# A change to a kernel

A Trainium2 kernel in Tile. Each change is traced through the code before it is run; then its result is given, and at the end why.

## The inputs

From the reference program:

~~~python
D_MODEL = 1024
BATCH = 1
SEQ = 1024
DEPTH = 2
GRID_W = 64
CTX_LEN = 256
HEAD_DIM = 64
N_Q_HEADS = 8
N_KV_HEADS = 2
Q_GROUP = N_Q_HEADS // N_KV_HEADS
ATTN_WIDTH = N_Q_HEADS * HEAD_DIM
KV_WIDTH = N_KV_HEADS * HEAD_DIM
CHUNK = 128
N_SG_GROUPS = 4
SG_WIDTH = D_MODEL - ATTN_WIDTH
SG_GROUP_DIM = SG_WIDTH // N_SG_GROUPS
IN_WIDTH = ATTN_WIDTH + 2 * KV_WIDTH + 2 * SG_WIDTH
Q_BLOCK = 128
ROPE_THETA = 10000.0
AXIS_ROPE_DIM = HEAD_DIM // 2
CONV_WIDTH = 31
D_FF = ((8 * D_MODEL // 3 + 255) // 256) * 256
N_EVEN = (DEPTH + 1) // 2
N_ODD = DEPTH // 2
EPS = 1e-6
kernel_name = "hybrid_attn_sgmlp_conformer_dit"
_first_inputs = setup_inputs
_narrow_inputs = setup_inputs
~~~

The reference program's inputs, by name, type and shape:

~~~text
x: float32 [1, 1024, 1024]
c: float32 [1, 1024]
ctx: float32 [1, 256, 1024]
c_ctx: float32 [1024]
w_mod: float32 [2, 1024, 6144]
b_mod: float32 [2, 6144]
g_mix: float32 [2, 1024]
g_ffn: float32 [2, 1024]
w_ffn_in: float32 [2, 1024, 5632]
w_ffn_out: float32 [2, 2816, 1024]
w_in: float32 [1, 1024, 1792]
q_gain: float32 [1, 64]
k_gain: float32 [1, 64]
w_sp: float32 [1, 4, 128, 128]
b_sp: float32 [1, 4, 128]
w_out: float32 [1, 1024, 1024]
w_pw1: float32 [1, 1024, 2048]
b_pw1: float32 [1, 2048]
w_dw: float32 [1, 31, 1024]
b_dw: float32 [1, 1024]
ln_g: float32 [1, 1024]
ln_b: float32 [1, 1024]
w_pw2: float32 [1, 1024, 1024]
b_pw2: float32 [1, 1024]
g_final: float32 [1024]
~~~

## The kernel

This version passes the check below.

~~~python
from collections import deque
from contextlib import ExitStack
from itertools import chain
import numpy as np
import concourse.bass as bass
import concourse.tile as tile
from concourse import mybir
from concourse.masks import make_identity
from concourse._compat import with_exitstack
F32 = mybir.dt.float32
F32R = mybir.dt.float32r
AF = mybir.ActivationFunctionType
ALU = mybir.AluOpType
AX = mybir.AxisListType
P = 128
D = 1024
KD = D // P
SEQ = 1024
HALF = 512
NA = 496
NB = SEQ - NA
CTX = 256
NQ = 8
HD = 64
D_FF = 2816
NFF = D_FF // P
NCH = NFF // 2
NKT = (CTX + SEQ) // P
TAPS = 31
PAD = TAPS // 2
EPS = 1e-6
C_C2 = 0
C_BMOD = 16
C_GMIX = C_BMOD + 96
C_GFFN = C_GMIX + 16
C_BPW1 = C_GFFN + 16
C_BPW2 = C_BPW1 + 16
C_BDW = C_BPW2 + 8
C_LNG = C_BDW + 8
C_LNB = C_LNG + 8
C_GFIN = C_LNB + 8
C_WDW = C_GFIN + 8
NCOL = C_WDW + 8 * TAPS
MARK = None
class _InOrder:
    def __init__(self, tc, engine):
        self.tc, self.engine, self.pinned = tc, engine, False
    def __getattr__(self, name):
        op = getattr(self.engine, name)
        def call(*a, **k):
            ins = op(*a, **k)
            return self.tc.keep_in_program_order(ins) if self.pinned else ins
        return call
@with_exitstack
def hybrid_kernel(
    ctx: ExitStack,
    tc: tile.TileContext,
    xT: bass.AP,
    ctxT: bass.AP,
    pcol: bass.AP,
    gains: bass.AP,
    bsp: bass.AP,
    rope: bass.AP,
    wspT: bass.AP,
    wm_a: bass.AP,
    wm_b: bass.AP,
    w_in: bass.AP,
    w_out: bass.AP,
    ffn_in: bass.AP,
    ffn_out: bass.AP,
    pw1: bass.AP,
    pw2: bass.AP,
    outT: bass.AP,
):
    nc = tc.nc
    PS = bass.MemoryType.PSUM
    dve = _InOrder(tc, nc.vector)
    def mark(x):
        if MARK is not None:
            ins = nc.cur_bb.bb.instructions
            MARK.append((x, ins[-1].name if ins else ''))
    const = ctx.enter_context(tc.tile_pool(name="const", bufs=1))
    small = ctx.enter_context(tc.tile_pool(name="small", bufs=2))
    hpool = ctx.enter_context(tc.tile_pool(name="hpool", bufs=16))
    npool = ctx.enter_context(tc.tile_pool(name="npool", bufs=3))
    xpool = ctx.enter_context(tc.tile_pool(name="xpool", bufs=2))
    blkp = ctx.enter_context(tc.tile_pool(name="blkp", bufs=18))
    wpool = ctx.enter_context(tc.tile_pool(name="wpool", bufs=4))
    rawp = ctx.enter_context(tc.tile_pool(name="rawp", bufs=3))
    pa = ctx.enter_context(tc.tile_pool(name="pa", bufs=6, space=PS))
    pcn = ctx.enter_context(tc.tile_pool(name="pcn", bufs=2, space=PS))
    def htile(name="h", n=HALF):
        return hpool.tile([P, NB], F32, name=name, tag="h")[:, 0:n]
    def ntile(n=HALF, name="n"):
        return npool.tile([P, HALF], F32, name=name, tag="n")[:, 0:n]
    def xtile(n=HALF, name="x"):
        return xpool.tile([P, NB], F32, name=name, tag="x")[:, 0:n]
    def blk(name="blk", dtype=F32R, n=HALF):
        return blkp.tile([P, 2, NB], dtype, name=name, tag="blk")[:, :, 0:n]
    def psa(n=HALF, name="psa"):
        return pa.tile([P, HALF], F32, name=name, tag="a")[:, 0:n]
    def psc(n=HALF, name="psc"):
        return pcn.tile([P, HALF], F32, name=name, tag="c")[:, 0:n]
    def sm(n, tag):
        pool = small if tag in ("nv", "nr", "adr") else small1
        return pool.tile([P, n], F32, name=tag, tag=tag)
    def split(dst_hi, dst_lo, src):
        nc.scalar.activation(dst_hi, src, AF.Copy)
        dve.tensor_tensor(out=dst_lo, in0=src, in1=dst_hi.bitcast(F32), op=ALU.subtract)
    def copy_pool(dst, src):
        nc.gpsimd.tensor_scalar(out=dst, in0=src, scalar1=1.0, scalar2=1.0, op0=ALU.mult, op1=ALU.mult)
    pc = const.tile([P, NCOL], F32, name="pc")
    nc.sync.dma_start(out=pc, in_=pcol)
    ident = const.tile([P, P], F32, name="ident")
    make_identity(nc, ident)
    ones = const.tile([P, P], F32, name="ones")
    dve.memset(ones, 1.0)
    onesd = const.tile([P, P], F32, name="onesd")
    dve.memset(onesd, 1.0 / D)
    mhalf = const.tile([P, 1], F32, name="mhalf")
    dve.memset(mhalf, -0.5)
    mod = const.tile([P, 96], F32, name="mod")
    modc = const.tile([P, 16], F32, name="modc")
    gp = const.tile([P, 40], F32, name="gp")
    SH1, SC1, GT1, SH2, SC2, GT2 = 0, 8, 16, 24, 32, 40
    M1 = 48
    def col(c, n=1):
        return pc[:, c:c + n]
    def rsqrt_small(v, n, tag):
        r = sm(n, tag)
        nc.gpsimd.tensor_tensor(out=r, in0=v, in1=mhalf.broadcast_to([P, n]), op=ALU.pow)
        return r
    def load_raw(src):
        t = rawp.tile([P, 1024], F32, name="raw", tag="raw")
        nc.sync.dma_start(out=t, in_=src)
        return t
    def load_unit(src):
        return [load_raw(src[:, j * 1024:(j + 1) * 1024]) for j in range(2)]
    def split_unit(raws):
        out = []
        for raw in raws:
            w = wpool.tile([P, 2, 1024], F32R, name="w", tag="w")
            split(w[:, 0, :], w[:, 1, :], raw)
            out.append(w)
        return out
    def prep(src):
        return split_unit(load_unit(src))
    wqueue = deque()
    wready = deque()
    def next_w():
        if not wready:
            wready.append(prep(wqueue.popleft()))
        w = wready.popleft()
        if wqueue:
            wready.append(prep(wqueue.popleft()))
        return w
    def w_rhs(w, k, c0=0, c1=256):
        t = w[k // 4]
        o = (k % 4) * 256
        return t[:, 0, o + c0:o + c1], t[:, 1, o + c0:o + c1]
    def mm3(ps, pairs):
        n = len(pairs) * 3
        i = 0
        for lh, ll, rh, rl in pairs:
            for a, b in ((lh, rh), (lh, rl), (ll, rh)):
                nc.tensor.matmul(out=ps, lhsT=a, rhs=b, start=(i == 0), stop=(i == n - 1))
                i += 1
    def col_sums(out, a):
        nc.tensor.matmul(out=out, lhsT=a, rhs=ones[:, 0:1], start=True, stop=True)
    def rstd_bcast(s, n, scale):
        at = [min(o, n - P) for o in range(0, n, P)]
        nj = len(at)
        ps = psc(nj, "ps_v")
        for j, o in enumerate(at):
            col_sums(ps[:, j:j + 1], s[:, o:o + P])
        v = sm(nj, "nv")
        dve.tensor_scalar(out=v, in0=ps, scalar1=scale, scalar2=EPS, op0=ALU.mult, op1=ALU.add)
        r = rsqrt_small(v, nj, "nr")
        rb = psc(n, "rb")
        for j, o in enumerate(at):
            nc.tensor.matmul(out=rb[:, o:o + P], lhsT=r[:, j:j + 1].broadcast_to([P, P]), rhs=ident, start=True, stop=True)
        return rb
    def sumsq(tiles, n, alloc=ntile, eng=None):
        s = None
        for t in tiles:
            q = alloc(n, "sq")
            nc.scalar.activation(q, t, AF.Square)
            if s is None:
                s = q
            else:
                (eng or dve).tensor_tensor(out=s, in0=s, in1=q, op=ALU.add)
        return s
    xm = [None, None]
    def new_xm(half):
        xm[half] = [blk("xm") for _ in range(KD)]
    def norm_mod_out(tiles, rb, inplace, g, b, outs):
        for k, t in enumerate(tiles):
            y = t if inplace else ntile(t.shape[-1], "xh")
            hi, lo = outs(k)
            gk, bk = g[:, k:k + 1], b[:, k:k + 1]
            dve.scalar_tensor_tensor(out=y, in0=t, scalar=gk, in1=rb, op0=ALU.mult, op1=ALU.mult)
            nc.scalar.activation(hi, y, AF.Identity, bias=bk)
            dve.scalar_tensor_tensor(out=lo, in0=y, scalar=bk, in1=hi.bitcast(F32), op0=ALU.add, op1=ALU.subtract)
    def norm_xm(half, tiles, g, b, cs=slice(0, HALF), inplace=False):
        n = cs.stop - cs.start
        rb = rstd_bcast(sumsq(tiles, n), n, 1.0 / D)
        norm_mod_out(tiles, rb, inplace, gp[:, g:g + KD], mod[:, b:b + KD], lambda k: (xm[half][k][:, 0, cs], xm[half][k][:, 1, cs]))
    def load_pairs(half, k0, n):
        out = []
        for k in range(k0, k0 + n):
            if k % 2 == 0:
                t = blk("xp", F32)
            nc.sync.dma_start(out=t[:, k % 2, :], in_=xT[half, k])
            out.append(t[:, k % 2, :])
        return out
    STAGES = (("u", 0), ("q", 0), ("q", 1), ("u", 1), ("v", 0), ("v", 1))
    H1 = 5
    XO = (1, 3)
    s2 = const.tile([P, 16], F32, name="s2")
    nc.scalar.activation(s2, col(C_C2, 16), AF.Silu)
    s2v = s2.rearrange("p (k two) -> p k two", two=2)
    mps = [psa(name="mps") for _ in range(3)]
    macc = [xtile(name="macc") for _ in range(2)]
    def weighted_add(acc, w, cs, first):
        if first:
            dve.tensor_scalar(out=acc, in0=w, scalar1=cs, scalar2=None, op0=ALU.mult)
        else:
            dve.scalar_tensor_tensor(out=acc, in0=w, scalar=cs, in1=acc, op0=ALU.mult, op1=ALU.add)
    def square_sum(s, t, n, alloc=ntile):
        q = alloc(n, "sq")
        nc.scalar.activation(q, t, AF.Square)
        if s is None:
            return q
        dve.tensor_tensor(out=s, in0=s, in1=q, op=ALU.add)
        return s
    def hats(ks):
        for t in xA[ks]:
            dve.tensor_tensor(out=t, in0=t, in1=rbA, op=ALU.mult)
    PN = True
    dve.pinned = PN
    xA = []
    sA = None
    for k in range(KD):
        if k < 4:
            ws = []
            for i in range(2):
                t = blk("wma", F32)
                nc.sync.dma_start(out=t, in_=wm_a[k][:, i * 1024:(i + 1) * 1024].rearrange("p (a b) -> p a b", a=2))
                ws += [t[:, 0, :], t[:, 1, :]]
        else:
            t = wpool.tile([P, 2048], F32, name="wma", tag="w")
            nc.sync.dma_start(out=t, in_=wm_a[k])
            ws = [t[:, j * 512:(j + 1) * 512] for j in range(4)]
        if k in XO:
            xA += load_pairs(0, 4 * XO.index(k), 4)
        if k == 5:
            wqueue.append(w_in[2])
            wqueue.extend(w_in[{"q": 0, "u": 3, "v": 5}[kind] + g] for kind, g in STAGES)
            wqueue.extend(w_out[g] for _ in range(2) for g in range(4))
        for j in range(3):
            nc.tensor.matmul(out=mps[j][0:2, :], lhsT=s2v[:, k, :], rhs=ws[j], start=(k == 0), stop=(k == KD - 1))
        for e in range(2):
            weighted_add(macc[e], ws[3], s2v[:, k, e:e + 1], k == 0)
        if 3 <= k < 7:
            for t in xA[2 * (k - 3):2 * (k - 2)]:
                sA = square_sum(sA, t, HALF)
        if k == 6:
            rbA = rstd_bcast(sA, HALF, 1.0 / D)
            hats(slice(0, H1))
    mcol = psc(32, "mcol")
    for i in range(4):
        for e in range(2):
            col_sums(mcol[:, 24 + 2 * i + e:25 + 2 * i + e], macc[e][:, i * P:(i + 1) * P])
    hats(slice(H1, KD))
    wready.append(prep(wqueue.popleft()))
    xc = []
    for j in range(2):
        t = blk("xc", F32)
        nc.sync.dma_start(out=t, in_=ctxT[j])
        xc.append(t)
    xhC = [xc[k // 4][:, (k // 2) % 2, (k % 2) * CTX:(k % 2 + 1) * CTX] for k in range(KD)]
    xB = load_pairs(1, 0, KD)
    def gscale(dst, sc, g):
        return dve.scalar_tensor_tensor(out=gp[:, dst:dst + 8], in0=sc, scalar=1.0, in1=col(g, 8),
                                              op0=ALU.add, op1=ALU.mult)
    mrow = []
    for j in range(3):
        t = htile("mrow")
        nc.scalar.activation(t[0:2, :], mps[j][0:2, :], AF.Copy)
        mrow.append(t)
    for i in range(12):
        nc.tensor.transpose(mcol[:, 2 * i:2 * i + 2], mrow[i // 4][0:2, (i % 4) * P:(i % 4 + 1) * P], ident[0:2, 0:2])
    mcv = mcol.rearrange("p (i two) -> p i two", two=2)
    dve.tensor_tensor(out=mod[:, 0:16], in0=mcv[:, :, 0], in1=col(C_BMOD, 16), op=ALU.add)
    gscale(0, mod[:, 8:16], C_GMIX)
    adaln_acc = {}
    def adaln_group(g):
        acc = xtile(name="acc")
        for k in range(KD):
            if g < 8:
                w = ntile(name="wmb")
                nc.sync.dma_start(out=w, in_=wm_b[g, k // 4][:, (k % 4) * 512:(k % 4 + 1) * 512])
            elif k % 2 == 0:
                w2 = load_raw(wm_b[g, k // 4][:, (k % 4) * 512:(k % 4 + 2) * 512])
                w = w2[:, 0:512]
            else:
                w = w2[:, 512:1024]
            weighted_add(acc, w, s2v[:, k, 0:1], k == 0)
        adaln_acc[g] = acc
    def adaln_finish(g):
        acc = adaln_acc.pop(g)
        ps = psc(name="adps")
        for j in range(4):
            nc.tensor.transpose(ps[:, j * P:(j + 1) * P], acc[:, j * P:(j + 1) * P], ident)
        o = 16 + 4 * g
        t = sm(4, "adr")
        dve.tensor_reduce(out=t, in_=ps.rearrange("p (j q) -> p j q", q=P), axis=AX.X, op=ALU.add)
        dve.tensor_tensor(out=mod[:, o:o + 4], in0=t, in1=col(C_BMOD + o, 4), op=ALU.add)
    adaln_at = [0]
    LOW = 0
    def adaln_to(end):
        while adaln_at[0] < min(end, 10):
            g = adaln_at[0]
            if g > 1:
                adaln_finish(g - 2)
            if g < 8:
                with tc.high_priority(offset=LOW):
                    adaln_group(g)
            adaln_at[0] += 1
    p1 = ExitStack()
    kvpool = p1.enter_context(tc.tile_pool(name="kvpool", bufs=1))
    tpool = p1.enter_context(tc.tile_pool(name="tpool", bufs=6))
    small1 = p1.enter_context(tc.tile_pool(name="small1", bufs=2))
    def ttile(n, name="t"):
        return tpool.tile([P, 256], F32, name=name, tag="t")[:, 0:n]
    kst1 = kvpool.tile([P, 2, NKT * P], F32R, name="kst1")
    kst2 = kvpool.tile([P, 2, NKT * P], F32R, name="kst2")
    v1 = kvpool.tile([P, NKT * 2, P], F32R, name="v1")
    v2 = kvpool.tile([P, NKT * 2, HD], F32R, name="v2")
    gt = htile("gt")
    nc.sync.dma_start(out=gt[:, 0:256], in_=gains.partition_broadcast(P))
    rt = []
    for i in range(2):
        t = htile("rt")
        nc.sync.dma_start(out=t, in_=rope[i])
        rt.append(t)
    def table(i, g):
        t = htile("tab")
        nc.gpsimd.tensor_tensor(out=t.rearrange("p (t d) -> p t d", d=HD),
                                in0=rt[i].rearrange("p (t d) -> p t d", d=HD),
                                in1=gt[:, g * HD:(g + 1) * HD].unsqueeze(1).broadcast_to([P, 8, HD]), op=ALU.mult)
        return t
    mark("xmA")
    BE = 0
    PK = 0
    SB = ntile
    new_xm(0)
    act = _InOrder(tc, nc.scalar)
    act.pinned = True
    def shift(k):
        g, b, xh = gp[:, k:k + 1], mod[:, SH1 + k:SH1 + k + 1], xA[k]
        if k % 2:
            dve.tensor_scalar(out=xh, in0=xh, scalar1=g, scalar2=b, op0=ALU.mult, op1=ALU.add)
        else:
            act.activation(xh, xh, AF.Identity, bias=b, scale=g)
    def parts(k):
        t = xm[0][k]
        act.activation(t[:, 0, :], xA[k], AF.Copy)
        dve.tensor_tensor(out=t[:, 1, :], in0=xA[k], in1=t[:, 0, :].bitcast(F32), op=ALU.subtract)
    shift(1)
    for k in range(0, KD, 2):
        shift(k)
        if k + 3 < KD:
            shift(k + 3)
        parts(k + 1)
        parts(k)
    dve.tensor_tensor(out=modc, in0=mcv[:, :, 1], in1=col(C_BMOD, 16), op=ALU.add)
    gscale(8, modc[:, 8:16], C_GMIX)
    kC, kS, qC, qS = table(0, 2), table(1, 3), table(0, 0), table(1, 1)
    xcm = [blk("xcm") for _ in range(4)]
    def xc_dst(k):
        b = xcm[k // 2]
        sl = slice((k % 2) * CTX, (k % 2 + 1) * CTX)
        return b[:, 0, sl], b[:, 1, sl]
    def norm_b():
        new_xm(1)
        norm_mod_out(xB, rbB, True, gp[:, 0:KD], mod[:, SH1:SH1 + KD], lambda k: (xm[1][k][:, 0, 0:HALF], xm[1][k][:, 1, 0:HALF]))
    rbC = rstd_bcast(sumsq(xhC, CTX), CTX, 1.0 / D)
    rbB = rstd_bcast(sumsq(xB, HALF, SB), HALF, 1.0 / D)
    norm_mod_out(xhC, rbC, True, gp[:, 8:16], modc[:, 0:8], xc_dst)
    if BE:
        norm_b()
    def lat(k, tt):
        b = xm[tt // 4][k]
        sl = slice((tt % 4) * P, (tt % 4 + 1) * P)
        return b[:, 0, sl], b[:, 1, sl]
    def head_norm(ps, nh, sq):
        n = nh * HD
        nc.scalar.activation(sq, ps, AF.Square)
        ss = sm(nh, "ss")
        dve.tensor_reduce(out=ss, in_=sq.rearrange("p (h d) -> p h d", d=HD), axis=AX.X, op=ALU.add)
        v = sm(nh, "hv")
        dve.tensor_scalar(out=v, in0=ss, scalar1=1.0 / HD, scalar2=EPS, op0=ALU.mult, op1=ALU.add)
        r = rsqrt_small(v, nh, "hr")
        qn = ttile(n, "qn")
        for h in range(nh):
            hs = slice(h * HD, (h + 1) * HD)
            nc.scalar.activation(qn[:, hs], ps[:, hs], AF.Copy, scale=r[:, h:h + 1])
        return qn
    def rotate(qn, nh, tC, tS, tt, out):
        cb = tC[:, tt * HD:(tt + 1) * HD].unsqueeze(1).broadcast_to([P, nh, HD])
        sb = tS[:, tt * HD:(tt + 1) * HD].rearrange("p (a two e) -> p a two e", two=2, e=16)
        qv = qn.rearrange("p (h a two e) -> p h a two e", a=2, two=2, e=16)
        tv = out.rearrange("p (h a two e) -> p h a two e", a=2, two=2, e=16)
        for i in range(2):
            nc.gpsimd.tensor_tensor(out=tv[:, :, :, i, :], in0=qv[:, :, :, 1 - i, :],
                                    in1=sb[:, :, i, :].unsqueeze(1).broadcast_to([P, nh, 2, 16]), op=ALU.mult)
        q3 = qn.rearrange("p (h d) -> p h d", d=HD)
        dve.tensor_tensor(out=q3, in0=q3, in1=cb, op=ALU.mult)
        dve.tensor_tensor(out=out, in0=qn, in1=out, op=ALU.add)
    later = deque()
    def flush(n=0):
        while len(later) > n:
            later.popleft()()
    ktps = {}
    def kv_tile(kt):
        ps = psa(256, "kvps")
        if kt < 2:
            pairs = [(*(a[:, kt * P:(kt + 1) * P] for a in xc_dst(k)), *w_rhs(wkv, k)) for k in range(KD)]
        else:
            pairs = [(*lat(k, kt - 2), *w_rhs(wkv, k)) for k in range(KD)]
        mm3(ps, pairs)
        for j in range(2):
            split(v1[:, kt * 2 + j, 0:HD], v2[:, kt * 2 + j, :], ps[:, 128 + j * HD:128 + (j + 1) * HD])
        kr = ttile(128, "kr")
        kn = head_norm(ps[:, 0:128], 2, kr)
        if kt < 2:
            dve.tensor_tensor(out=kr.rearrange("p (h d) -> p h d", d=HD),
                                    in0=kn.rearrange("p (h d) -> p h d", d=HD),
                                    in1=gt[:, 2 * HD:3 * HD].unsqueeze(1).broadcast_to([P, 2, HD]), op=ALU.mult)
        else:
            rotate(kn, 2, kC, kS, kt - 2, kr)
        def turn():
            kts = (0, 1) if kt < 2 else (2, 3, 4, 5) if kt < 6 else (6, 7, 8, 9)
            pos = kt - kts[0]
            n = len(kts) * P
            if pos == 0:
                ktps[kts] = psc(n, "ktp")
            ktp = ktps[kts]
            nc.tensor.transpose(ktp[:, pos * P:(pos + 1) * P], kr, ident)
            if kt != kts[-1]:
                return
            o = kts[0] * P
            for j in range(2):
                src = ktp[j * HD:(j + 1) * HD, :]
                hi = kst1[0:HD, j, o:o + n]
                split(hi, kst1[HD:P, j, o:o + n], src)
                nc.gpsimd.tensor_scalar(out=kst2[0:HD, j, o:o + n], in0=hi.bitcast(F32), scalar1=1.0, scalar2=1.0,
                                        op0=ALU.mult, op1=ALU.mult)
        later.append(turn)
        flush(2)
    ut = {}
    def su_half(g, wsu, half):
        for j in range(2):
            ps = psa(name="ups")
            mm3(ps, [(*w_rhs(wsu, k, j * P, (j + 1) * P), xm[half][k][:, 0, :], xm[half][k][:, 1, :])
                     for k in range(KD)])
            u = htile("u")
            nc.scalar.activation(u, ps, AF.Gelu_apprx_tanh)
            ut[2 * g + j, half] = u
    for j in range(2):
        copy_pool(kst2[HD:HD + 1, j, :].rearrange("p (a b) -> p a b", b=P),
                  ones[0:1, :].unsqueeze(1).broadcast_to([1, NKT, P]))
    copy_pool(v1[:, :, HD:P], ones[:, 0:HD].unsqueeze(1).broadcast_to([P, NKT * 2, HD]))
    LAG = 5
    UO = 1
    AP = (3, 4, 6, 7, 8, 8, 8)
    VB = 3
    VT = 0
    mark("kvA")
    wkv = next_w()
    for kt in range(2, 6):
        kv_tile(kt)
    if not PK:
        flush()
        dve.pinned = False
    if not BE:
        norm_b()
    if PK:
        flush()
        dve.pinned = False
    if UO == 1:
        wu = next_w()
        su_half(0, wu, 0)
    mark("kvC")
    for kt in range(0, 2):
        kv_tile(kt)
    flush()
    if UO == 2:
        wu = next_w()
        su_half(0, wu, 0)
    mark("kvB")
    for kt in range(6, 10):
        kv_tile(kt)
    flush()
    mark("q")
    qr = [htile("qr") for _ in range(8)]
    def q_tile(g, tt, wq):
        ps = psa(256, "qps")
        mm3(ps, [(*lat(k, tt), *w_rhs(wq, k)) for k in range(KD)])
        out = qr[tt][:, g * 256:(g + 1) * 256]
        qn = head_norm(ps, 4, out)
        rotate(qn, 4, qC, qS, tt, out)
    bspt = htile("bspt")
    nc.sync.dma_start(out=bspt, in_=bsp.partition_broadcast(P))
    wspt = htile("wspt")
    nc.sync.dma_start(out=wspt, in_=wspT)
    cat = [[None] * KD, [None] * KD]
    sgt = {}
    mixes = {}
    def sv_tile(g, tt, wsv):
        ps = psa(256, "vps")
        mm3(ps, [(*lat(k, tt), *w_rhs(wsv, k)) for k in range(KD)])
        gv = ttile(256, "gv")
        nc.scalar.activation(gv, ps, AF.Gelu_apprx_tanh)
        mv = sm(4, "mv")
        for j in range(2):
            st = sm(6, "st")
            dve.bn_stats(out=st, in_=gv[:, j * P:(j + 1) * P])
            dve.bn_aggr(out=mv[:, 2 * j:2 * j + 2], in_=st)
        va = sm(2, "va")
        dve.tensor_scalar(out=va, in0=mv.rearrange("p (j two) -> p j two", two=2)[:, :, 1], scalar1=EPS,
                                scalar2=None, op0=ALU.add)
        r = rsqrt_small(va, 2, "vr")
        for j in range(2):
            dve.tensor_scalar(out=gv[:, j * P:(j + 1) * P], in0=gv[:, j * P:(j + 1) * P],
                                    scalar1=mv[:, 2 * j:2 * j + 1], scalar2=r[:, j:j + 1],
                                    op0=ALU.subtract, op1=ALU.mult)
        def mix():
            half, o = tt // 4, (tt % 4) * P
            if tt % 4 == 0:
                mixes[g, half] = [psa(name="mix") for _ in range(2)]
            mx = mixes[g, half]
            for j in range(2):
                gi = 2 * g + j
                nc.tensor.matmul(out=mx[j][:, o:o + P], lhsT=gv[:, j * P:(j + 1) * P],
                                 rhs=wspt[:, gi * P:(gi + 1) * P], start=True, stop=True)
            if tt % 4 < 3:
                return
            sgt[half, g] = blk("sg", F32) if half else \
                rawp.tile([P, 1024], F32, name="sg", tag="raw").rearrange("p (a b) -> p a b", a=2)
            for j in range(2):
                gi = 2 * g + j
                t = sgt[half, g][:, j, :]
                dve.tensor_tensor(out=t.rearrange("p (m q) -> p m q", q=P),
                                        in0=mx[j].rearrange("p (m q) -> p m q", q=P),
                                        in1=bspt[:, gi * P:(gi + 1) * P].unsqueeze(1).broadcast_to([P, 4, P]),
                                        op=ALU.add)
                nc.gpsimd.tensor_tensor(out=t, in0=t, in1=ut.pop((gi, half)), op=ALU.mult)
        later.append(mix)
        flush(2)
    PIN = True
    def pin(ins):
        if PIN:
            tc.keep_in_program_order(ins)
    def q_prep(half, pair):
        tp = psc(name="qtp")
        for j in range(4):
            pin(nc.tensor.transpose(tp[:, j * P:(j + 1) * P], qr[half * 4 + j][:, pair * P:(pair + 1) * P], ident))
        out = []
        for e in range(2):
            b = blk("qst")
            src = tp[e * HD:(e + 1) * HD, :]
            split(b[0:HD, 0, :], b[0:HD, 1, :], src)
            nc.scalar.activation(b[HD:P, 0, :], src, AF.Copy)
            out.append(b)
        return out
    def idle(n):
        for _ in range(n):
            yield
    I1 = 10
    I2 = 2
    I3 = 0
    I4 = 2
    def q_max(b, h):
        kv = h // 4
        mp = sm(12, "mp")
        for j in range(4):
            for s, (o, n) in enumerate(((0, 512), (512, 512), (1024, 256))):
                ps = psc(n, "mx")
                pin(nc.tensor.matmul(out=ps, lhsT=b[0:HD, 0, j * P:(j + 1) * P], rhs=kst1[0:HD, kv, o:o + n],
                                 start=True, stop=True))
                dve.tensor_reduce(out=mp[:, 3 * j + s:3 * j + s + 1], in_=ps, axis=AX.X, op=ALU.max)
                yield
        m = sm(4, "m")
        dve.tensor_reduce(out=m, in_=mp.rearrange("p (j s) -> p j s", s=3), axis=AX.X, op=ALU.max)
        yield from idle(I2)
        ps = psc(name="mrow_ps")
        for j in range(4):
            pin(nc.tensor.transpose(ps[0:1, j * P:(j + 1) * P], m[:, j:j + 1], ident))
        nc.scalar.activation(b[HD:HD + 1, 1, :], ps[0:1, :], AF.Copy, scale=-1.0)
    def probs(b, h, kt):
        kv = h // 4
        st = psa(name="st")
        ks = slice(kt * P, (kt + 1) * P)
        pin(nc.tensor.matmul(out=st, lhsT=kst1[:, kv, ks], rhs=b[:, 0, :], start=True, stop=False))
        pin(nc.tensor.matmul(out=st, lhsT=kst2[0:HD + 1, kv, ks], rhs=b[0:HD + 1, 1, :], start=False, stop=True))
        p = htile("p")
        nc.scalar.activation(p, st, AF.Exp, scale=HD ** -0.5)
        t = blk("pb")
        if kt % 2:
            nc.scalar.activation(t[:, 0, :], p, AF.Copy)
        else:
            nc.gpsimd.tensor_scalar(out=t[:, 0, :], in0=p, scalar1=1.0, scalar2=1.0, op0=ALU.mult, op1=ALU.mult)
        eng = nc.gpsimd if kt % 5 in (1, 3) else dve
        eng.tensor_tensor(out=t[:, 1, :], in0=p, in1=t[:, 0, :].bitcast(F32), op=ALU.subtract)
        return t
    def weigh(o, t, h, kt):
        vi = kt * 2 + h // 4
        pin(nc.tensor.matmul(out=o, lhsT=v1[:, vi, :], rhs=t[:, 0, :], start=(kt == 0), stop=False))
        pin(nc.tensor.matmul(out=o[0:HD, :], lhsT=v2[:, vi, :], rhs=t[:, 0, :], start=False, stop=False))
        pin(nc.tensor.matmul(out=o, lhsT=v1[:, vi, :], rhs=t[:, 1, :], start=False, stop=(kt == NKT - 1)))
    units = [(half, pair, e) for half in range(2) for pair in range(4) for e in range(2)]
    qb = {}
    prepped = set()
    def prep_unit(i):
        if i >= len(units):
            return
        half, pair, e = units[i]
        if e == 0:
            qb[half, pair, 0], qb[half, pair, 1] = q_prep(half, pair)
            yield from idle(I1)
        yield from q_max(qb[units[i]], 2 * pair + e)
        prepped.add(i)
        yield from idle((I3, I4)[e])
    DEEP = 2
    bg = chain(*(prep_unit(n) for n in range(DEEP)))
    adaln_to(AP[0])
    for kind, g in STAGES[:4]:
        mark(kind)
        if kind == "u":
            if UO and g == 0:
                su_half(0, wu, 1)
            else:
                w = next_w()
                for half in range(2):
                    su_half(g, w, half)
        else:
            w = next_w()
            for tt in range(8):
                q_tile(g, tt, w)
        adaln_to(AP[1 + STAGES.index((kind, g))])
    mark("v")
    wv = [next_w(), next_w()]
    for half in range(2):
        for g in range(2):
            for tt in range(4 * half, 4 * half + 4):
                sv_tile(g, tt, wv[g])
                if tt >= VT:
                    for _ in range(VB):
                        next(bg, None)
            if half == 0:
                adaln_to(AP[5 + g])
    flush()
    def finish_pair(half, pair, ot, rs):
        rr = ntile(name="rr")
        nc.scalar.activation(rr, rs, AF.Ln)
        nc.scalar.activation(rr, rr, AF.Exp, scale=-1.0)
        nc.gpsimd.tensor_tensor(out=rs, in0=rs, in1=rr, op=ALU.mult)
        nc.gpsimd.tensor_scalar(out=rs, in0=rs, scalar1=-1.0, scalar2=2.0, op0=ALU.mult, op1=ALU.add)
        nc.gpsimd.tensor_tensor(out=rr, in0=rr, in1=rs, op=ALU.mult)
        nc.gpsimd.tensor_tensor(out=ot, in0=ot, in1=rr, op=ALU.mult)
        cat[half][pair] = ot
        yield
    mark("attn")
    tc.keep_in_program_order(nc.scalar.preload_act_table_set("natural_log_exp_and_others"))
    for _ in bg:
        pass
    BG = 20
    FB = 0
    steps = [(i, kt) for i in range(len(units)) for kt in range(NKT)]
    pend = deque()
    bg = chain(*(prep_unit(n) for n in range(DEEP, len(units))))
    fin = deque()
    for n in range(len(steps) + LAG):
        if n < len(steps):
            i, kt = steps[n]
            while i not in prepped:
                next(bg)
            half, pair, e = units[i]
            pend.append(probs(qb[units[i]], 2 * pair + e, kt))
            next(bg, None)
        with tc.high_priority(offset=FB):
            if fin and next(fin[0], 0) == 0:
                fin.popleft()
        if n % 18 == 10:
            adaln_to(AP[6] + 1 + n // 18)
        if n < LAG:
            next(bg, None)
            continue
        i, kt = steps[n - LAG]
        half, pair, e = units[i]
        if kt == 0:
            o = psa(name="o")
            if e == 0:
                ot, rs = htile("ot"), htile("rs")
        weigh(o, pend.popleft(), 2 * pair + e, kt)
        next(bg, None)
        if kt < NKT - 1:
            continue
        qb.pop(units[i])
        nc.scalar.activation(ot[e * HD:(e + 1) * HD, :], o[0:HD, :], AF.Copy)
        nc.scalar.activation(rs[e * HD:(e + 1) * HD, :], o[HD:P, :], AF.Copy)
        if e == 1:
            fin.append(finish_pair(half, pair, ot, rs))
    for f in fin:
        for _ in f:
            pass
    gscale(16, mod[:, SC2:SC2 + 8], C_GFFN)
    mark("wout")
    hT = [[None] * KD, [None] * KD]
    def res_evac(half, gate, cs=slice(0, HALF)):
        def f(d, ps):
            h = hT[half][d][:, cs]
            gc = mod[:, gate + d:gate + d + 1]
            if EV[0] and d in EVF + EVN:
                t = (ntile if d in EVN else ftile)(cs.stop - cs.start, "ev")
                nc.scalar.activation(t, ps, AF.Copy, scale=gc)
                dve.tensor_tensor(out=h, in0=t, in1=h, op=ALU.add)
                return
            dve.scalar_tensor_tensor(out=h, in0=ps, scalar=gc, in1=h, op0=ALU.mult, op1=ALU.add)
        return f
    EV0 = 0
    EVF = (0, 2, 4)
    EVN = ()
    EV1 = 1
    EV2 = 0
    EV = [EV0]
    def set_ev(x):
        EV[0] = x
    for half in range(2):
        cat[half][4:] = [sgt[half, f // 2][:, f % 2, :] for f in range(4)]
        for k in (4, 5, 6, 7, 0, 1, 2, 3):
            b = blk("cat")
            split(b[:, 0, :], b[:, 1, :], cat[half][k])
            cat[half][k] = b
        for k in range(KD):
            t = htile("h")
            nc.sync.dma_start(out=t, in_=xT[half, k])
            hT[half][k] = t
    p1.close()
    NF = 3
    fpool = ctx.enter_context(tc.tile_pool(name="fpool", bufs=NF, reuse_waits="tile"))
    def ftile(n=HALF, name="f"):
        return fpool.tile([P, HALF], F32, name=name, tag="f")[:, 0:n]
    actx = ExitStack()
    actp = actx.enter_context(tc.tile_pool(name="actp", bufs=8, reuse_waits="tile"))
    def wout_step(g, half):
        def run(w):
            ev = res_evac(half, GT1)
            for j in range(2):
                ps = psa(name="wo")
                mm3(ps, [(*w_rhs(w, k, j * P, (j + 1) * P), cat[half][k][:, 0, :], cat[half][k][:, 1, :])
                         for k in range(KD)])
                ev(2 * g + j, ps)
        return "queued", run
    A = ((0, 0, HALF),)
    B = ((1, 0, HALF),)
    acts = {}
    def ffn_in_step(l, t, pieces, alloc):
        def run(w):
            for half, c0, c1 in pieces:
                cs = slice(c0, c1)
                for i in range(2):
                    ps = psa(c1 - c0, "gu")
                    mm3(ps, [(w[i][:, 0, k * P:(k + 1) * P], w[i][:, 1, k * P:(k + 1) * P], xm[half][k][:, 0, cs],
                              xm[half][k][:, 1, cs]) for k in range(KD)])
                    if i == 0:
                        sg = ftile(c1 - c0, "silu")
                        nc.scalar.activation(sg, ps, AF.Silu)
                dve.tensor_tensor(out=sg, in0=ps, in1=sg, op=ALU.mult)
                if (t, half) not in acts:
                    acts[t, half] = alloc()
                a = acts[t, half]
                split(a[:, 0, cs], a[:, 1, cs], sg)
        return ffn_in[l, t], run
    def ffn_out_step(l, c, pieces, gate):
        def run(w):
            for half, c0, c1 in pieces:
                cs = slice(c0, c1)
                ev = res_evac(half, gate, cs)
                for d in range(KD):
                    ps = psa(c1 - c0, "fo")
                    mm3(ps, [(w[i][:, 0, d * P:(d + 1) * P], w[i][:, 1, d * P:(d + 1) * P],
                              acts[2 * c + i, half][:, 0, cs], acts[2 * c + i, half][:, 1, cs]) for i in range(2)])
                    ev(d, ps)
            for half in {p[0] for p in pieces}:
                for i in range(2):
                    del acts[2 * c + i, half]
        return ffn_out[l, c], run
    def ffn_steps(l, plan, gate, alloc):
        out, prev = [], None
        for c, pieces in plan:
            out.append(ffn_in_step(l, 2 * c, pieces, alloc))
            out.append(ffn_in_step(l, 2 * c + 1, pieces, alloc))
            if prev is not None:
                out.append(prev)
            prev = ffn_out_step(l, c, pieces, gate)
        return out + [prev]
    def run_steps(steps):
        wqueue.extend(st[0] for st in steps if st[0] is not None and not isinstance(st[0], str))
        for src, fn in steps:
            if src is None:
                fn()
            else:
                fn(next_w())
    def call(fn, *a):
        return None, lambda: fn(*a)
    AHEAD = 1500
    def ahead(fn, *a):
        def run():
            with tc.high_priority(offset=AHEAD):
                fn(*a)
        return None, run
    def pool_act():
        return actp.tile([P, 2, HALF], F32R, name="act", tag="act")
    def norm(half, g, b, pieces):
        xm[half] = [blk("xm", n=pieces[-1][2]) for _ in range(KD)]
        for _, c0, c1 in pieces:
            norm_xm(half, [t[:, c0:c1] for t in hT[half]], g, b, slice(c0, c1))
    dram = ctx.enter_context(tc.tile_pool(name="spill", bufs=1, space=bass.MemoryType.DRAM))
    spill = [dram.tile([P, SEQ], F32, name=f"spill{d}") for d in range(KD)]
    def norm_spill(half):
        for d in range(KD):
            nc.sync.dma_start(out=spill[d][:, half * HALF:(half + 1) * HALF], in_=hT[half][d])
        new_xm(half)
        norm_xm(half, [t[:, :] for t in hT[half]], 24, M1 + SH1, inplace=True)
    def reload(half):
        o, n = half * NA, NB if half else NA
        hT[half] = []
        for d in range(KD):
            t = htile("h", n)
            nc.sync.dma_start(out=t, in_=spill[d][:, o:o + n])
            hT[half].append(t)
    def adaln_step(i):
        if i < 12:
            adaln_group(8 + i)
        if i > 0:
            adaln_finish(7 + i)
        if i == 12:
            gscale(24, mod[:, M1 + SC1:M1 + SC1 + 8], C_GMIX + 8)
            gscale(32, mod[:, M1 + SC2:M1 + SC2 + 8], C_GFFN + 8)
    NB0 = 3
    steps = [wout_step(g, 0) for g in range(4)] + [ahead(norm, 0, 16, SH2, A)]
    steps += [wout_step(g, 1) for g in range(4)] + [ahead(norm, 1, 16, SH2, B), call(mark, "ffn0")]
    s0 = ffn_steps(0, [(c, A + B) for c in range(NB0)] + [(c, A) for c in range(NB0, NCH)], GT2, pool_act)
    for i, st in enumerate(s0):
        steps.append(st)
        if i % 2 == 1 and i // 2 <= 12:
            steps.append(call(adaln_step, i // 2))
    run_steps(steps)
    actx.close()
    mark("pw1")
    glu, glus = [None, None], [ExitStack(), ctx]
    def open_glu(half):
        n = (PAD + HALF, 2 * PAD + NB)[half]
        pool = glus[half].enter_context(tc.tile_pool(name=f"glu{half}", bufs=1, side=("right", "left")[half], reuse_waits="tile"))
        glu[half] = [pool.tile([P, n], F32, name=f"glu{half}{c}") for c in range(KD)]
        for g in glu[half]:
            nc.gpsimd.memset(g[:, n - PAD:n] if half else g[:, 0:PAD], 0.0)
    accp = ctx.enter_context(tc.tile_pool(name="accp", bufs=1, reuse_waits="tile"))
    conv = [None, None]
    NP = 5
    def taps(c, half):
        n = NB if half else NA
        out = htile("conv", n)
        conv[half].append(out)
        nd = TAPS - NP
        g = glu[half][c]
        def wc(t):
            return col(C_WDW + c * TAPS + t)
        for t in range(nd, TAPS):
            if t == nd:
                pacc = accp.tile([P, NB], F32, name="pacc", tag="pacc")[:, 0:n]
                nc.scalar.activation(pacc, g[:, t:t + n], AF.Copy, scale=wc(t))
            else:
                tmp = xtile(n, "ptmp")
                nc.scalar.activation(tmp, g[:, t:t + n], AF.Copy, scale=wc(t))
                nc.gpsimd.tensor_tensor(out=pacc, in0=pacc, in1=tmp, op=ALU.add)
        for t in range(nd):
            if t == 0:
                dve.tensor_scalar(out=out, in0=g[:, t:t + n], scalar1=wc(t), scalar2=col(C_BDW + c),
                                        op0=ALU.mult, op1=ALU.add)
            else:
                dve.scalar_tensor_tensor(out=out, in0=g[:, t:t + n], scalar=wc(t), in1=out,
                                               op0=ALU.mult, op1=ALU.add)
        if NP:
            dve.tensor_tensor(out=out, in0=out, in1=pacc, op=ALU.add)
    def convolve(half):
        conv[half] = []
        for c in range(KD):
            taps(c, half)
    def pw1_step(c, half):
        def run(w):
            pss = []
            for i in range(2):
                ps = psa(name="pw1")
                mm3(ps, [(w[i][:, 0, k * P:(k + 1) * P], w[i][:, 1, k * P:(k + 1) * P], xm[half][k][:, 0, :],
                          xm[half][k][:, 1, :]) for k in range(KD)])
                pss.append(ps)
            sg = ftile(name="sig")
            nc.scalar.activation(sg, pss[1], AF.Sigmoid, bias=col(C_BPW1 + 8 + c))
            o = HALF - NA + PAD if half else PAD
            dve.scalar_tensor_tensor(out=glu[half][c][:, o:o + HALF], in0=pss[0], scalar=col(C_BPW1 + c),
                                           in1=sg, op0=ALU.add, op1=ALU.mult)
            if half:
                nc.scalar.activation(glu[1][c][:, 0:o], glu[0][c][:, NA:NA + o], AF.Copy)
        return pw1[c], run
    sw = [None, None]
    def ln_swish(half, pieces):
        sw[half] = [blk("sw", n=NB if half else NA) for _ in range(KD)]
        for _, c0, c1 in pieces:
            ln_piece(half, c0, c1)
    def ln_piece(half, c0, c1):
        n = c1 - c0
        tl = [conv[half][c][:, c0:c1] for c in range(KD)]
        s = ntile(n, "lns")
        dve.tensor_tensor(out=s, in0=tl[0], in1=tl[1], op=ALU.add)
        for c in range(2, KD):
            dve.tensor_tensor(out=s, in0=s, in1=tl[c], op=ALU.add)
        mb = psc(n, "mb")
        nc.tensor.matmul(out=mb, lhsT=onesd, rhs=s, start=True, stop=True)
        for c in range(KD):
            dve.tensor_tensor(out=tl[c], in0=tl[c], in1=mb, op=ALU.subtract)
        q = sumsq(tl, n)
        rb = rstd_bcast(q, n, 1.0 / D)
        for c in range(KD):
            dve.tensor_tensor(out=tl[c], in0=tl[c], in1=rb, op=ALU.mult)
            nc.scalar.activation(tl[c], tl[c], AF.Silu, scale=col(C_LNG + c), bias=col(C_LNB + c))
            b = sw[half][c]
            split(b[:, 0, c0:c1], b[:, 1, c0:c1], tl[c])
    def pw2_step(g, pieces):
        def run(w):
            for half, c0, c1 in pieces:
                cs = slice(c0, c1)
                for j in range(2):
                    d = 2 * g + j
                    ps = psa(c1 - c0, "pw2")
                    mm3(ps, [(*w_rhs(w, k, j * P, (j + 1) * P), sw[half][k][:, 0, cs], sw[half][k][:, 1, cs])
                             for k in range(KD)])
                    t = ftile(c1 - c0, "pw2t")
                    nc.scalar.activation(t, ps, AF.Identity, bias=col(C_BPW2 + d))
                    h = hT[half][d][:, cs]
                    dve.scalar_tensor_tensor(out=h, in0=t, scalar=mod[:, M1 + GT1 + d:M1 + GT1 + d + 1], in1=h,
                                                   op0=ALU.mult, op1=ALU.add)
        return pw2[g], run
    latex = ExitStack()
    latep = [None]
    def open_late():
        latep[0] = latex.enter_context(tc.tile_pool(name="latep", bufs=4, reuse_waits="tile"))
    def late_act():
        return latep[0].tile([P, 2, HALF], F32R, name="act", tag="act")
    act1p = [None]
    def open_act1():
        glus[0].close()
        act1p[0] = ctx.enter_context(tc.tile_pool(name="act1p", bufs=4, side="right", reuse_waits="tile"))
    def act1():
        return act1p[0].tile([P, 2, NA], F32R, name="act", tag="act")
    def blk_act_b():
        return blk("act", n=NB)
    A2 = ((0, 0, NA),)
    B2 = ((1, 0, NB // 2), (1, NB // 2, NB))
    FA = 8
    open_glu(0)
    open_late()
    late = ffn_steps(0, [(c, B) for c in range(NB0, NCH)], GT2, late_act)
    steps = late[0:2] + [ahead(norm_spill, 0)] + late[2:3]
    steps += [pw1_step(c, 0) for c in range(KD)]
    steps += [call(set_ev, EV1)] + late[3:]
    steps += [call(mark, "convA")]
    steps += [call(convolve, 0), ahead(ln_swish, 0, A2)]
    steps += [call(latex.close), call(open_glu, 1), ahead(norm_spill, 1), call(reload, 0)]
    steps += [call(mark, "pw2A")]
    steps += [pw2_step(g, A2) for g in range(4)]
    steps += [call(mark, "pw1B")]
    steps += [pw1_step(c, 1) for c in range(KD)]
    steps += [ahead(norm, 0, 32, M1 + SH2, A2)]
    steps += [call(open_act1), call(mark, "ffn1A")]
    steps += ffn_steps(1, [(c, A2) for c in range(FA)], M1 + GT2, act1)
    steps += [call(mark, "convB")]
    steps += [call(convolve, 1), ahead(ln_swish, 1, B2), call(reload, 1)]
    steps += [call(mark, "pw2B")]
    steps += [pw2_step(g, B2) for g in range(4)]
    steps += [ahead(norm, 1, 32, M1 + SH2, B2)]
    steps += [call(mark, "ffn1B"), call(set_ev, EV2)]
    steps += ffn_steps(1, [(c, A2) for c in range(FA, NCH)], M1 + GT2, act1)
    steps += ffn_steps(1, [(c, B2) for c in range(NCH)], M1 + GT2, blk_act_b)
    run_steps(steps)
    mark("final")
    for half, c0, c1 in A2 + B2:
        n = c1 - c0
        sq = ftile if c0 else ntile
        rb = rstd_bcast(sumsq([t[:, c0:c1] for t in hT[half]], n, sq), n, 1.0 / D)
        o = half * NA + c0
        for k in range(0, KD, 2):
            t = blk("fin", F32, n)
            for e in range(2):
                dve.scalar_tensor_tensor(out=t[:, e, :], in0=hT[half][k + e][:, c0:c1], scalar=col(C_GFIN + k + e),
                                               in1=rb, op0=ALU.mult, op1=ALU.mult)
            nc.sync.dma_start(out=outT[k:k + 2, :, o:o + n].rearrange("k p n -> p k n"), in_=t)
def _layout(x, c, ctx, c_ctx, w_mod, b_mod, g_mix, g_ffn, w_ffn_in, w_ffn_out, w_in, q_gain, k_gain, w_sp, b_sp,
            w_out, w_pw1, b_pw1, w_dw, b_dw, ln_g, ln_b, w_pw2, b_pw2, g_final):
    f = np.ascontiguousarray
    def cols(v):
        return np.asarray(v).reshape(-1, P).T
    xT = f(np.asarray(x)[0].reshape(2, HALF, KD, P).transpose(0, 2, 3, 1))
    ctxT = f(np.asarray(ctx)[0].reshape(CTX, 2, 2, 2, P).transpose(1, 4, 2, 3, 0).reshape(2, P, 2, 2 * CTX))
    c2 = np.stack([cols(np.asarray(c)[0]), cols(c_ctx)], axis=2).reshape(P, 16)
    pcol = f(np.concatenate(
        [c2, cols(b_mod), cols(g_mix), cols(g_ffn), cols(b_pw1), cols(b_pw2), cols(b_dw), cols(ln_g), cols(ln_b),
         cols(g_final), np.asarray(w_dw)[0].reshape(TAPS, KD, P).transpose(2, 1, 0).reshape(P, KD * TAPS)], axis=1))
    sw = np.arange(HD).reshape(2, 2, 16)[:, ::-1].reshape(HD)
    qg, kg = np.asarray(q_gain)[0], np.asarray(k_gain)[0]
    gains = f(np.concatenate([qg, qg[sw], kg, kg[sw]]))
    bsp = f(np.asarray(b_sp)[0].reshape(-1))
    inv = np.float32(10000.0) ** (-np.arange(0, 32, 2, dtype=np.float32) / np.float32(32))
    tok = np.arange(SEQ)
    ar = (tok // 64).astype(np.float32)[:, None] * inv
    ac = (tok % 64).astype(np.float32)[:, None] * inv
    tC = np.concatenate([np.cos(ar), np.cos(ar), np.cos(ac), np.cos(ac)], axis=1)
    tS = np.concatenate([-np.sin(ar), np.sin(ar), -np.sin(ac), np.sin(ac)], axis=1)
    rope = f(np.stack([tC, tS]).reshape(2, 8, P, HD).transpose(0, 2, 1, 3).reshape(2, P, 8 * HD))
    wspT = f(np.asarray(w_sp)[0].transpose(2, 0, 1).reshape(P, 4 * P))
    wm = np.asarray(w_mod)
    wm_a = f(wm[0][:, 0:2048].reshape(KD, P, 2048))
    rest = np.concatenate([wm[0][:, 2048:], wm[1]], axis=1)
    wm_b = f(rest.reshape(2, 4, P, 20, 512).transpose(3, 0, 2, 1, 4).reshape(20, 2, P, 2048))
    def by_cols(w, n):
        w = np.asarray(w)
        return f(w.reshape(KD, P, n, 256).transpose(2, 1, 0, 3).reshape(n, P, 2048))
    def gated(w, n):
        w = np.asarray(w)
        return w.reshape(KD, P, 2, n, P).transpose(3, 1, 2, 0, 4).reshape(n, P, 2048)
    ffi = f(np.stack([gated(w, NFF) for w in np.asarray(w_ffn_in)]))
    ffo = f(np.asarray(w_ffn_out).reshape(2, NCH, 2, P, D).transpose(0, 1, 3, 2, 4).reshape(2, NCH, P, 2048))
    return dict(xT=xT, ctxT=ctxT, pcol=pcol, gains=gains, bsp=bsp, rope=rope, wspT=wspT, wm_a=wm_a, wm_b=wm_b,
                w_in=by_cols(np.asarray(w_in)[0], 7), w_out=by_cols(np.asarray(w_out)[0], 4), ffn_in=ffi,
                ffn_out=ffo, pw1=f(gated(np.asarray(w_pw1)[0], 8)), pw2=by_cols(np.asarray(w_pw2)[0], 4))
def kernel(**inputs):
    import concourse.bacc as _bacc
    import concourse.tile as _tile
    from concourse import mybir as _mybir
    from concourse.bass_utils import run_bass_kernel_spmd as _run
    nc = _bacc.Bacc("TRN2", target_bir_lowering=False, num_devices=1)
    arrays, args = {}, []
    for name, a in _layout(**inputs).items():
        arrays[f"in_{name}_dram"] = a
        args.append(nc.dram_tensor(f"in_{name}_dram", a.shape, _mybir.dt.from_np(a.dtype), kind="ExternalInput").ap())
    out = nc.dram_tensor("out_0_dram", (KD, P, SEQ), _mybir.dt.float32, kind="ExternalOutput").ap()
    with _tile.TileContext(nc, schedule_with_timeline_sim=True) as tc:
        hybrid_kernel(tc, *args, out)
    r = _run(nc, [arrays], core_ids=[0])
    got = np.asarray(r.results[0]["out_0_dram"])
    return np.ascontiguousarray(got.transpose(2, 0, 1).reshape(1, SEQ, D))
~~~

## The check

Each version is built for the chip and then run in the instruction-level simulator with its race detector on. The run must end, and the outputs must be finite and agree with the reference within bounds. A version can fail by a data race, a semaphore race, a deadlock, NaN or inf, wrong values, a read of memory that it has not written, or a refusal by the build. The simulator fills memory that was never written with NaN and refuses most reads of bytes that still belong to an earlier tile. Tile gives a tile its slot at its first write; tiles of one tag take their slots in the order in which the code first writes them, while other ready work may be reordered; a deadlock over slots is found when the kernel is built.

## Change 1, to the kernel above

~~~diff
--- before.py
+++ after.py
@@ -351,7 +351,7 @@
                                 in1=gt[:, g * HD:(g + 1) * HD].unsqueeze(1).broadcast_to([P, 8, HD]), op=ALU.mult)
         return t
     mark("xmA")
-    BE = 0
+    BE = 1
     PK = 0
     SB = ntile
     new_xm(0)
~~~

### Trace

1. The diff has one hunk: `BE = 0` becomes `BE = 1`.
   - `if BE: norm_b()` after the context norm now runs. `if not BE: norm_b()` after the kv tiles 2..5 no longer does.
   - Touched: tag "blk" (18 slots) through `new_xm(1)`, the PSUM tile `rbB` (tag "c", 2 slots), in-place writes to `xB`, and DVE order, because `dve.pinned` is still True at the new place.

2. Are the inputs of the moved call ready? `rbB = rstd_bcast(sumsq(xB, ...))` stands before the call. `gp[:, 0:KD]` comes from `gscale(0, ...)`, and `mod[:, 0:8]` from the add into `mod[:, 0:16]`. `xB` is loaded by `load_pairs(1, 0, KD)`. All precede it under the same names, so no unwritten read arises. Its operands are those of the old place, with one PSUM input per DVE instruction (`rb`). This closes.

3. Tag "c" around the move: `mcol` is last read by the `modc` add. Then come ps_v and rb for C, then ps_v and rb for B. `rbC` and `rbB` fill two slots. `rbC` ends with `norm_mod_out(xhC, ...)`, which is earlier in code. `norm_b` itself allocates nothing here, so this tag does not block.

4. Tag "blk" in first-write order: eight `wma`, with four `xp` of `xA` among them, then two `xc`, four `xp` of `xB`, eight `xm[0]`, four `xcm`, eight `xm[1]`.
   - The `wma` tiles end with the modulation loop.
   - `xc` + `xB` + `xA` + `xm[0]` = 2 + 4 + 4 + 8 = 18.
   - `xA` ends with `parts`, and `xcm` takes its four slots: 2 + 4 + 8 + 4 = 18.
   - After the context norm `xc` releases two slots.

5. `norm_b` by hand, with `inplace=True`, and `xB` stored two k per tile (`t[:, k % 2, :]`):
   - k=0: `xm[1][0]` takes the first free slot.
   - k=1: `xm[1][1]` takes the second. After `lo` of k=1, the `xB` pair 0 is free.
   - k=2: `xm[1][2]` takes that slot.
   - k=3: `nc.scalar.activation(hi, y, ...)` is the first write of `xm[1][3]`. Live are `xm[0]` 8, `xcm` 4, `xm[1]` 3 and `xB` pairs 1, 2, 3, making 18. Pair 1 holds `y` of k=3 itself, so it cannot be released. A nineteenth slot is wanted.

6. Who can release one? `xm[0]` is read by the kv tiles 2..5, `su_half`, and the q and v tiles. After the context norm `xcm` is read only by `kv_tile(0)` and `kv_tile(1)`. The earliest possible release is therefore an `xcm` tile, after matmuls of the kvC section. That code stands later than `norm_b` in either version, so the question is whether it can overtake the stalled writes.

7. Can kvC matmuls run ahead? They write `psa(256, "kvps")`, tag "a", six slots. After `mps` the order is kvps for kt=2,3,4,5, two `ups` from `su_half(0, wu, 0)`, then kvps for kt=0, the seventh. It needs one of these six slots to be released. The slot of kt=2 is released only after `split(v1..., v2..., ps...)`, whose second half is `dve.tensor_tensor(out=dst_lo, in0=src, ...)` reading that PSUM tile. Also, the `ups` tiles precede it in the tag and need `wu`, which is split through `dve` inside the `next_w()` that returns `wkv`.

8. Are those DVE instructions free to overtake? `_InOrder` calls `tc.keep_in_program_order(ins)` while `pinned` is True. `dve.pinned = False` comes only after the loop `for kt in range(2, 6)`. In the changed version `norm_b`'s `lo` for k=3 is pinned too, ahead of the `wu` split and the kt=2 split.
   - `lo(3)` needs `hi(3)`, and `hi(3)` needs a "blk" slot.
   - The slot needs `kv_tile(0)`'s and possibly `kv_tile(1)`'s matmuls to finish.
   - They need a tag "a" slot, such as that of kt=2, and the `wu` split before `ups`.
   - Those need DVE instructions pinned behind `lo(3)`.

   This is a closed cycle.

9. Check against the old place: there, the kt=2..5 DVE work precedes `norm_b`, and `dve.pinned = False` is set before it. The k=3 writes can wait while the `wu` split, already done, and the kvC evacuations proceed. The same 19-slot demand is then met by `xcm`'s release. The count is thus consistent with that order, and only the new order closes the cycle.

10. Remaining places: no new race is seen, since Tile orders the moved accesses by their tiles. Values would be unchanged if the schedule existed. No SBUF allocation grows.

11. Weighing: the slot shortage at `xm[1][3]` does not depend on timing, and the pinned DVE order removes the only escape. The forecast is a deadlock over slots, met while the kernel is being built, before any simulation.

Verdict before the run: it deadlocks (chance of passing: 4 in 100).

### Result

The version deadlocked.

~~~text
DeadlockException: Deadlock detected!
Tile raw_677 (needed by I-678, InstDMACopy from kernel.py::135) is waiting for a slot of tag 'raw' (without tag= or offset=, a tile's tag is its name) of pool 'rawp' (bufs=3); all of that tag's slots are held by raw_478, raw_480, raw_675.
Tile w_679 (needed by I-680, InstActivation from kernel.py::108) is waiting for a slot of tag 'w' (without tag= or offset=, a tile's tag is its name) of pool 'wpool' (bufs=4); all of that tag's slots are held by w_242, w_245, w_482, w_485.
Tile kvps_739 (needed by I-740, InstMatmult from kernel.py::166) is waiting for a slot of tag 'a' of pool 'pa' (bufs=6); all of that tag's slots are held by kvps_488, kvps_532, kvps_576, kvps_622, ups_685, ups_712.
Tile xm_446 (needed by I-461, InstActivation from kernel.py::202) is waiting for a slot of tag 'blk' of pool 'blkp' (bufs=18); all of that tag's slots are held by xcm_345, xcm_346, xcm_347, xcm_348, xm_303, xm_304, xm_305, xm_306, xm_307, xm_308, xm_309, xm_310, xm_443, xm_444, xm_445, xp_255, xp_258, xp_261.
Tile acc_1087 (needed by I-1090, InstTensorScalarPtr from kernel.py::51) is waiting for a slot of tag 'x' of pool 'xpool' (bufs=2); all of that tag's slots are held by acc_1029, acc_1054.
Tile wmb_1097 (needed by I-1098, InstDMACopy from kernel.py::302) is waiting for a slot of tag 'n' of pool 'npool' (bufs=3); all of that tag's slots are held by wmb_1088, wmb_1091, wmb_1094.
If the tiles on a line above must be live at the same time, raise bufs= for their tag or give some of them another tag.
  line 1060, in kernel: with _tile.TileContext(nc, schedule_with_timeline_sim=True) as tc:
~~~

## Trying a fix

Step 8 found it: xm_446 is `xm[1][3]`, and kvps_739 waits behind kvps_488 to kvps_622, whose DVE evacuations are pinned behind `norm_b`. The moved call needs the unpinned order it had before; ending the pin there lets kvC run without a nineteenth "blk" slot.

~~~diff
--- before.py
+++ after.py
@@ -390,4 +390,5 @@
     norm_mod_out(xhC, rbC, True, gp[:, 8:16], modc[:, 0:8], xc_dst)
     if BE:
+        dve.pinned = False
         norm_b()
     def lat(k, tt):
~~~

The `wu` split and the evacuations of kt=2..5 may now pass the stalled `lo(3)`, so kvC can run and `xcm` can release slots. Tag orders and space totals stay as in the passing kernel, and `rbB` holds one "c" slot beside the `ktp` tile as there. The risk is the DVE work of kt=2..5 and the `wu` split, now unpinned; their data dependences are still tracked, so a second fault is unlikely. Chance of passing: 90 in 100.

The patched version passed the check.

The pass confirms that the pinned DVE order closed the cycle: eighteen "blk" slots suffice once it ends before `norm_b()`, and no second fault showed; the patched version was not run on a chip. The patch cures the fault and keeps the early call. It gives up the program order that change 1 put on `norm_b`, which the kernel did not pin, and that of the DVE work of the `wu` split, kt=2..5 and the `flush()` after them, where the later `dve.pinned = False` now changes nothing.

## Why change 1 failed

Two rules decide it: a tile gets its slot at its first write, which the page states, and DVE instructions issued while `pinned` is True pass through `keep_in_program_order`, which the code shows. The pinned `lo(3)` waits for `hi(3)`, an unpinned `nc.scalar` instruction that waits for a slot, and so holds back the pinned DVE work that would lead to that slot's release. Before the change, `norm_b()` stood after the loop over kt=2..5 and after `dve.pinned = False`, which protected it.

On a chip. The build stops while the instructions are being ordered, so no program exists and nothing reaches a chip.

The trace in hindsight. The forecast was right, and steps 5 to 8 decided it. The patched version's pass bears out step 8's pinned order as the link that closes the ring, and step 9's account of the old place, where the same demand is met by `xcm`'s release.

One link that step 7 brings in and step 8 counts does not hold: kt=0 did not wait for the `wu` split before `ups`. The two `ups` already hold slots in the message: the first product of `mm3` reads only the hi half of `wu`, which `nc.scalar` writes, so the pinned subtract of that split did not keep `ups` from its slots. The ring closes all the same: the evacuations of kt=2..5 are pinned behind `lo(3)`, and so is that subtract, whose lo half the third product of `mm3` needs before the `ups` can free their slots.

To carry over. When a block of first writes is moved earlier into a region where one engine is kept in program order, count the live slots of its tag at each write, and check that whatever frees the missing slot needs no instruction pinned behind one that waits, directly or through another engine, for that slot.
